# A change to a kernel

A Trainium2 kernel in raw Bass. Each change is traced through the code before it is run; then its result is given, and at the end why.

## The inputs

From the reference program:

~~~python
D_MODEL = 4096
BATCH = 1
SEQ = 512
DEPTH = 1
N_MEM = 256
D_MIX = D_MODEL
HEAD_DIM = 128
ATT_WIDTH = D_MIX // 2
ATT_HEADS = ATT_WIDTH // HEAD_DIM
ATT_KV_HEADS = 4
KV_WIDTH = ATT_KV_HEADS * HEAD_DIM
WINDOW = 128
BLOCK = 128
ROPE_THETA = 500000.0
ROT_DIM = HEAD_DIM // 4
LRU_WIDTH = D_MIX // 4
LRU_BLOCKS = 8
LRU_BLOCK_DIM = LRU_WIDTH // LRU_BLOCKS
CONV_WIDTH = 4
CONV_PAD = (2, 1)
LRU_C = 8.0
MEM_HEADS = 4
MEM_WIDTH = D_MIX // 4
MEM_HEAD_DIM = MEM_WIDTH // MEM_HEADS
EPS = 1e-6
SPLIT_WIDTHS = [ATT_WIDTH, KV_WIDTH, KV_WIDTH, LRU_WIDTH, MEM_WIDTH, ATT_WIDTH, LRU_WIDTH, MEM_WIDTH]
IN_WIDTH = sum(SPLIT_WIDTHS)
kernel_name = "hymba_bidir_swa_rglru_memxattn"
_drawn_inputs = setup_inputs
def setup_inputs(seed: int = 0) -> dict:
    key = jax.random.key(seed)
    ks = jax.random.split(key, 20)
    f32 = jnp.float32
    nrm = lambda k, shape, scale: jax.random.normal(k, shape, f32) * scale
    gain = lambda k, shape: 1.0 + 0.1 * jax.random.normal(k, shape, f32)
    u = jax.random.uniform(ks[11], (DEPTH, 2, LRU_WIDTH), f32, 0.9, 0.999)
    a0 = jnp.power(u, 1.0 / LRU_C)
    lam = jnp.log(a0) - jnp.log1p(-a0)
    return {
        "x": nrm(ks[0], (BATCH, SEQ, D_MODEL), 1.0),
        "mem": nrm(ks[1], (BATCH, N_MEM, D_MODEL), 1.0),
        "pre_norm_gain": gain(ks[2], (DEPTH, D_MODEL)),
        "w_in": nrm(ks[3], (DEPTH, D_MODEL, IN_WIDTH), D_MODEL ** -0.5),
        "att_sink": nrm(ks[4], (DEPTH, ATT_HEADS), 0.5),
        "conv_w": nrm(ks[5], (DEPTH, CONV_WIDTH, LRU_WIDTH), CONV_WIDTH ** -0.5),
        "conv_b": nrm(ks[6], (DEPTH, LRU_WIDTH), 0.02),
        "lru_w_a": nrm(ks[7], (DEPTH, 2, LRU_BLOCKS, LRU_BLOCK_DIM, LRU_BLOCK_DIM), LRU_BLOCK_DIM ** -0.5),
        "lru_b_a": nrm(ks[8], (DEPTH, 2, LRU_WIDTH), 0.02),
        "lru_w_x": nrm(ks[9], (DEPTH, 2, LRU_BLOCKS, LRU_BLOCK_DIM, LRU_BLOCK_DIM), LRU_BLOCK_DIM ** -0.5),
        "lru_b_x": nrm(ks[10], (DEPTH, 2, LRU_WIDTH), 0.02),
        "lru_lambda": lam,
        "mem_norm_gain": gain(ks[12], (DEPTH, D_MODEL)),
        "w_mem_kv": nrm(ks[13], (DEPTH, D_MODEL, 2 * MEM_WIDTH), D_MODEL ** -0.5),
        "att_out_gain": gain(ks[14], (DEPTH, ATT_WIDTH)),
        "lru_out_gain": gain(ks[15], (DEPTH, LRU_WIDTH)),
        "mem_out_gain": gain(ks[16], (DEPTH, MEM_WIDTH)),
        "w_out": nrm(ks[17], (DEPTH, D_MIX, D_MODEL), D_MIX ** -0.5),
        "post_norm_gain": gain(ks[18], (DEPTH, D_MODEL)),
    }
def setup_inputs(seed=0):
    import zlib
    import numpy as np
    out = dict(_drawn_inputs(seed))
    spreads = {}
    factors = {'att_sink': 8.0, 'lru_b_a': 38.373, 'lru_b_x': 23.35}
    for name, (base, spread) in spreads.items():
        noise = np.random.default_rng([zlib.crc32(name.encode()), seed]).standard_normal(out[name].shape)
        drawn = base * np.exp(spread * noise) if base else spread * noise
        out[name] = __import__('jax').numpy.asarray(drawn.astype(out[name].dtype))
    for name, factor in factors.items():
        out[name] = (out[name] * factor).astype(out[name].dtype)
    return out
~~~

## The kernel

This version passes the check below. Parts that the changes do not touch are left out, as marked.

~~~python
from contextlib import ExitStack, contextmanager
import numpy as np
import concourse.bass as bass
from concourse import mybir
F32 = mybir.dt.float32
F32R = mybir.dt.float32r
ALU = mybir.AluOpType
ACT = mybir.ActivationFunctionType
AX = mybir.AxisListType
P = 128
D_MODEL = 4096
SEQ = 512
N_MEM = 256
EPS = 1e-6
KT = D_MODEL // P
NT = 4
BW = NT * P
SB = SEQ // P
MB = N_MEM // P
HEADS = 16
# ... lines 21 to 23 left out
MEM_D = 256
MEM_SCALE = float(MEM_D) ** -0.5
# ... lines 26 to 29 left out
FIRST = 1
B_XLRU, B_K, B_V, B_Q, B_QMEM, B_Z, B_OUT, B_END = 4, 6, 7, 8, 12, 14, 22, 30
B_LRU, B_ATT, B_MEMATT = 6, 10, 14
RAW = 4
MEM_RAW = 8
B_MEM_END = 4
# ... lines 36 to 41 stand in the diff
PT_FIRST = (0, 1, 4, 7)
PT_AT = (0, 2, 5, 8)
G_MEM, G_PRE, G_OUT, N_GAINS = 0, 32, 64, 96
PAR = 88
C_CONVW, C_CONVB, C_BA, C_BX, C_LAM = 0, 32, 40, 56, 72
def hymba(nc, x, mem, pre_g, w_in, sink, conv_w, conv_b, w_a, b_a, w_x, b_x, lam, mem_g, w_mem,
          g_att, g_lru, g_mem, w_out, post_g, rope_cos, rope_sin, band_mask, identity, out):
    ctx = ExitStack()
    with ctx:
        def sem(name):
            return ctx.enter_context(nc.semaphore(name))
        used = {}
        def at(offset, name, shape, dt=F32):
            used[name] = offset + 32 * ((int(np.prod(shape[1:])) + 7) // 8)
            return nc.alloc_sbuf_tensor_at(name, shape, dt, offset=offset)
        class Region:
            def __init__(self, start, end):
                self.now, self.end = start, end
            def __call__(self, name, shape, dt=F32):
                t = at(self.now, name, shape, dt)
# ... lines 62 to 77 left out
        W = Region(LO + KT * SEQ * 4, top)
# ... lines 79 to 90 left out
        stage = W("stage", [P, NT, SEQ])
        sq_acc = W("sq_acc", [P, SEQ])
        sq_tmp = W("sq_tmp", [P, SEQ])
        at_side = W.now
        R = Region(at_side, top)
# ... lines 96 to 103 left out
        R.now = at_side + 20480
        m_rms = R("m_rms", [P, N_MEM])
        w_more = R("w_more", [P, MEM_RAW - RAW, BW])
        R = Region(at_side, top)
        r_bc = R("r_bc", [P, 3, SEQ])
        at_late = R.now
# ... lines 110 to 112 left out
        at_mixer = R.now
        R = Region(at_mixer, top)
# ... lines 115 to 124 left out
        R = Region(at_mixer, top)
        q_at, k_at, v_at = R.now, R.now + SEQ * 4, R.now + SEQ * 8
# ... lines 127 to 129 left out
        q_lo = at(q_at, "q_lo", [P, SEQ], F32R)
        k_lo = at(k_at, "k_lo", [P, SEQ], F32R)
        v_lo = at(v_at, "v_lo", [P, SEQ], F32R)
        R.now += 32
# ... lines 134 to 136 left out
        k_hi = R("k_hi", [P, SEQ], F32R)
        v_hi = R("v_hi", [P, SEQ], F32R)
        probs = R("probs", [P, 2, 3 * P])
        pt_hi = R("pt_hi", [P, 10, P], F32R)
# ... lines 141 to 158 stand in the diff
        g_hi = R("g_hi", [P, 2, SEQ], F32R)
        g_lo = R("g_lo", [P, 2, SEQ], F32R)
        o_buf = R("o_buf", [P, 2, SB, BW])
        post_row = R("post_row", [P, BW])
        o_ss = R("o_ss", [P, SB, 8])
        x_end = at(at_late, "x_end", [P, D_MODEL // 2])
        G = [ctx.enter_context(nc.psum_tensor(f"gemm{n}", [P, SEQ], F32)) for n in range(NT)]
        X = [ctx.enter_context(nc.psum_tensor(f"side{n}", [P, SEQ], F32)) for n in range(4)]
        def scratch(name, shape, dt=F32):
            return nc.dram_tensor(name, shape, dt, kind="Internal").ap()
        kvT = scratch("kvT", [4 * BW, N_MEM])
        projT = scratch("projT", [10 * BW, SEQ])
        yT = scratch("yT", [D_MODEL, SEQ])
# ... lines 172 to 178 left out
        proj_stored, y_stored, g_stored = sem("proj_stored"), sem("y_stored"), sem("g_stored")
# ... lines 180 to 193 left out
        scored, row_max, max_neg, sink_diff = (sem(n) for n in ("scored", "row_max", "max_neg", "sink_diff"))
# ... lines 195 to 197 left out
        y_out, y_sq, y_acc, y_free = sem("y_out"), sem("y_sq"), sem("y_acc"), sem("y_free")
        l_zero, l_xin, l_win, conv = (sem(n) for n in ("l_zero", "l_xin", "l_win", "conv"))
        l_mm, l_sig, l_exp, l_asq, l_ix = (sem(n) for n in ("l_mm", "l_sig", "l_exp", "l_asq", "l_ix"))
        l_neg, l_mult, l_b, l_scan, l_sum = (sem(n) for n in ("l_neg", "l_mult", "l_b", "l_scan", "l_sum"))
        mq_in, mk_in, mv_in = sem("mq_in"), sem("mk_in"), sem("mv_in")
        mq_hid, mq_lod, mk_hid, mk_lod = (sem(n) for n in ("mq_hid", "mq_lod", "mk_hid", "mk_lod"))
# ... lines 204 to 210 stand in the diff
        y_in = [sem(f"y_in{i}") for i in range(4)]
        acc_zero, post_in, o_sq, o_out = (sem(n) for n in ("acc_zero", "post_in", "o_sq", "o_out"))
        o_stored, o_free = sem("o_stored"), sem("o_free")
        passed = sem("passed")
# ... lines 215 to 217 left out
        def f32(ap):
            return ap.bitcast(F32)
# ... lines 220 to 223 left out
        def column(tile, i):
            return tile[:, i:i + 1] if isinstance(i, int) else tile[:, bass.ds(i, 1)]
        def m_lo_tile(k):
            return m_lo[:, k, :]
        def raw_slot(B, k, mem=False):
            if mem or (isinstance(B, int) and B < B_MEM_END):
# ... lines 230 to 240 left out
        def _(sp):
# ... lines 242 to 304 left out
            def lru_loads(B):
                def go(k):
                    for i, s in enumerate(TILE_AT):
                        if k == s:
                            t = (B - B_LRU) * 2 + i
                            sp.wait_ge(l_zero, 2)
                            sp.wait_ge(proj_stored, 64 * B - 64)
                            sp.wait_ge(conv, FIRST + 4 * t)
                            sp.dma_start(l_in[:, 2:2 + SEQ], projT[bass.ds(t * P, P), :]).then_inc(l_xin, 16)
# ... lines 314 to 323 left out
            def att_loads(B):
                def go(k):
                    g = B - B_ATT
                    if k == 0:
                        sp.wait_ge(proj_stored, 64 * B_Q)
# ... lines 329 to 331 left out
                        sp.wait_ge(scored, FIRST + 16 * g)
                        sp.dma_start(k_raw[:, :], projT[bass.ds(g * P + 2 * BW, P), :]).then_inc(k_in, 16)
                    for i, s in enumerate(HEAD_AT):
                        if k == (1 if i == 0 else HEAD_AT[i - 1] + 9):
                            if i == 0:
                                sp.wait_ge(proj_stored, 64 * B - 64)
                            sp.wait_ge(scored, FIRST + 16 * g + 4 * i)
                            sp.dma_start(q_raw[:, :], projT[bass.ds(g * BW + (4 * BW + i * P), P), :])\
                              .then_inc(q_in, 16)
                    if k == 3:
                        sp.wait_ge(pv_done, FIRST + 4 * g)
                        sp.dma_start(v_raw[:, :], projT[bass.ds(g * P + 3 * BW, P), :]).then_inc(v_in, 16)
                return go
            with sp.Fori(B_ATT, B_ATT + 2) as B:
                w_block(B, w_in, B - B_Q, att_loads(B))
            with sp.Fori(B_ATT + 2, B_MEMATT) as B:
                w_block(B, w_in, B - 4, att_loads(B))
            def mem_loads(k):
                for h, s in enumerate(MEMHEAD_AT):
# ... lines 351 to 369 stand in the diff
                    n = k - 9
                    if 0 <= n < NT:
                        if n == 0:
                            sp.wait_ge(y_stored, 16 * 32)
                        sp.wait_ge(g_mul, FIRST + 4 * (B - 15) + n)
                        if not (isinstance(B, int) and B == 15):
                            sp.wait_ge(g_norm, FIRST + 4 * (B - 15))
                        sp.wait_ge(g_lod, FIRST + 4 * (B - 15))
                        sp.dma_start(g_y[:, n, :], yT[bass.ds((B - 15) * BW + n * P, P), :]).then_inc(gy_in[n], 16)
                return go
            with sp.Fori(B_Z + 1, B_OUT - 1) as B:
                w_block(B, w_in, B - 4, gate_loads(B))
            def y_load(t):
                sp.wait_ge(unit_done, 32 * (B_OUT - 1) + t + 1)
                sp.wait_ge(g_stored, 128 * (t // NT + 1))
# ... lines 385 to 409 left out
            def fin_load(j, loaded):
# ... lines 411 to 414 left out
                sp.dma_start(o_fin[:, :, j * BW:(j + 1) * BW],
                             o_rows[:, j * BW:(j + 1) * BW].rearrange("(b p) n -> p b n", p=P)).then_inc(loaded, 16)
# ... lines 417 to 433 left out
        def _(pe):
# ... lines 435 to 455 left out
            def after_gate(B):
                def wait(n):
                    pe.wait_ge(z_held, 4 * (B - 1 - B_Z) + n + 1)
# ... lines 459 to 526 left out
            def attention(B):
                g = B - B_ATT
                def scores(h, i):
# ... lines 530 to 538 left out
                    pe.matmul(s, q_lo[:, q], k_hi[:, kk], start=False, stop=True).then_inc(scored, 1)
                def turn(h, i):
                    pe.wait_ge(normed, 4 * h + i + 1)
                    if i < 2:
                        pe.wait_ge(pt_lod, FIRST + 4 * h)
                        pe.wait_ge(y_sq, FIRST + LRU_TILES + h)
# ... lines 545 to 563 left out
                def go(k):
                    if k == 1:
# ... lines 566 to 568 left out
                        pe.wait_ge(y_sq, FIRST + LRU_TILES + 4 * g)
# ... lines 570 to 600 left out
            def mem_attention(k):
                if k == 0:
                    pe.wait_ge(y_acc, FIRST + 24)
# ... lines 604 to 606 left out
                for h, s in enumerate(MEMHEAD_AT):
                    if k == s + 9:
                        mem_values(h)
                for h, s in enumerate(MEMHEAD_AT):
                    if k == s + 1:
                        pe.wait_ge(mv_in, 16 * h + 16)
                        if h:
                            pe.wait_ge(mp_lod, 2 * h)
                        else:
                            pe.wait_ge(r_sqrt, 2)
                        for b in range(MB):
                            for t in range(2):
                                tr = pe.transpose(X[2][:, (2 * b + t) * P:(2 * b + t + 1) * P],
                                                  mv_raw[:, t * N_MEM + b * P:t * N_MEM + (b + 1) * P], ident[:, :])
                        tr.then_inc(mv_trd, 1)
# ... lines 622 to 628 stand in the diff
                            for t in range(2):
                                kk = slice(t * N_MEM, (t + 1) * N_MEM)
                                pe.matmul(o, mq_hi[:, t, q], mk_hi[:, kk], start=(i % 2 == 0 and t == 0), stop=False,
                                          skip_group_check=True)
                                pe.matmul(o, mq_hi[:, t, q], mk_lo[:, kk], start=False, stop=False,
                                          skip_group_check=True)
                                mm = pe.matmul(o, mq_lo[:, t, q], mk_hi[:, kk], start=False,
                                               stop=(t == 1), skip_group_check=True)
                            if i % 2:
                                mm.then_inc(m_scored, 1)
                    if k == s + 7:
                        pe.wait_ge(m_norm, SB * h + SB)
                        pe.wait_ge(mv_lod, h + 1)
                        for b in range(MB):
# ... lines 643 to 645 left out
                            tr.then_inc(mp_trd, 1)
            def mem_values(h):
                pe.wait_ge(mp_lod, 2 * h + 2)
                pe.wait_ge(m_exp, SB * h + SB)
                for t in range(2):
                    for b in range(MB):
                        v = slice(b * MEM_D + t * P, b * MEM_D + (t + 1) * P)
                        pe.matmul(X[t][:, :], mv_hi[:, v], mpt_hi[:, b, :], start=(b == 0), stop=False)
                        pe.matmul(X[t][:, :], mv_hi[:, v], mpt_lo[:, b, :], start=False, stop=False)
                        mm = pe.matmul(X[t][:, :], mv_lo[:, v], mpt_hi[:, b, :], start=False, stop=(b == MB - 1))
# ... lines 656 to 664 stand in the diff
                gemm(B, u_hi, u_lo_tile, bank_free=after_gate(B))
            def y_ready(k):
                if k % 8 == 0:
                    pe.wait_ge(y_in[k // 8], 256)
# ... lines 669 to 694 left out
        def _(act):
            start_counts(act, l_sig, x_ev, y_sq)
            def split(B, k):
# ... lines 698 to 701 left out
                act.copy(w_hi[:, k % RING, :], raw).then_inc(hi_ready, 1)
# ... lines 703 to 706 left out
            def evac(B, width=SEQ):
                for n in (0, 2):
                    act.wait_ge(tile_done, 3 * B + n + 1)
                    act.copy(stage[:, n, 0:width], G[n][:, 0:width]).then_inc(act_evac, 1)
            def body(B, side=None, before=None, evacuate=evac):
                for j in range(LEAD, KT + LEAD):
                    b, k = (B, j) if j < KT else (B + 1, j - KT)
                    if before:
                        before(j)
                    if not (isinstance(B, int) and B == B_END - 1 and j >= KT):
                        split(b, k)
                    if side:
                        side(j - LEAD)
                evacuate(B)
            def proj_evac(B, width=SEQ):
                act.wait_ge(proj_stored, 64 * B)
# ... lines 723 to 728 left out
            act.copy(gains[:, :], X[2][:, 0:N_GAINS]).then_inc(par_ready, 1)
# ... lines 730 to 747 left out
            def second_side(t):
                if t < 8 and t % 2 == 0:
                    x_square(4 + t // 2)
                if t == 9:
                    act.wait_ge(par_tr, 2)
                    act.copy(par[:, :], X[3][:, 0:PAR]).then_inc(par_ready, 1)
# ... lines 754 to 769 left out
            body(3, x_out(3), before=lambda j: u_part(j - KT) if j >= KT else None,
                 evacuate=lambda B: proj_evac(B, N_MEM))
# ... lines 772 to 777 left out
            with act.Fori(B_LRU, B_ATT) as B:
                def lru(t):
                    for i, s in enumerate(TILE_AT):
# ... lines 781 to 788 left out
                        for d in range(2):
                            if t == s + 7 + d:
                                act.wait_ge(l_scan, FIRST + 2 * T)
                                act.wait_ge(y_sq, FIRST + T)
# ... lines 793 to 800 left out
                        if t == s + 15:
                            act.wait_ge(l_sum, T + 1)
                            act.wait_ge(y_acc, FIRST + T)
                            act.activation(sq_tmp[:, :], l_y[:, :], ACT.Square).then_inc(y_sq, 1)
                body(B, lru, evacuate=proj_evac)
            def attention(B):
                g = B - B_ATT
                def go(t):
                    if t == 0:
                        act.wait_ge(k_in, 16 * g + 16)
                        act.wait_ge(l_sum, LRU_TILES)
                        act.wait_ge(scored, FIRST + 16 * g)
                        act.copy(k_hi[:, :], k_raw[:, :]).then_inc(k_hid, 1)
                    if t == 2:
                        act.wait_ge(v_trd, FIRST + g + 1)
                        act.wait_ge(pv_done, FIRST + 4 * g)
                        act.copy(v_hi[:, :], X[2][:, :]).then_inc(v_hid, 1)
                    for i, s in enumerate(HEAD_AT):
                        h = 4 * g + i
                        if t == s + 8:
                            act.wait_ge(pv_done, FIRST + h + 1)
                            act.wait_ge(y_free, FIRST + LRU_TILES + h)
                            act.copy(y_sb[:, :], X[2][:, :]).then_inc(y_out, 1)
                            act.wait_ge(y_acc, FIRST + LRU_TILES + h)
                            act.activation(sq_tmp[:, :], X[2][:, :], ACT.Square).then_inc(y_sq, 1)
                    for i, s in enumerate(HEAD_AT):
                        h = 4 * g + i
                        if t == s:
                            act.wait_ge(q_in, 16 * h + 16)
                            act.wait_ge(scored, FIRST + 4 * h)
                            act.copy(q_hi[:, :], q_raw[:, :]).then_inc(q_hid, 1)
                        for pair in range(2):
                            if t == s + 1 + 3 * pair:
                                act.wait_ge(max_neg, 2 * h + pair + 1)
# ... lines 835 to 839 left out
                                act.wait_ge(sink_diff, 2 * h + pair + 1)
                                act.activation(srow[:, 16:18], srow[:, 12:14], ACT.Exp).then_inc(sink_exp, 1)
                            if t == s + 3 + 3 * pair:
                                for b in (2 * pair, 2 * pair + 1):
# ... lines 844 to 846 left out
                                    act.copy(pt_hi[:, PT_FIRST[b]:PT_FIRST[b] + 2 * nk - 1:2, :],
# ... lines 848 to 850 left out
            with act.Fori(B_ATT, B_MEMATT) as B:
                body(B, attention(B), evacuate=proj_evac)
            def rms(which, bank, width):
                act.wait_ge(r_sum, which + 1)
                act.activation(r_bc[:, which, :], X[bank][:, :], ACT.Sqrt, bias=eps[:, :],
                               scale=1.0 / width).then_inc(r_sqrt, 1)
            def sigmoids(B):
                for n in range(NT):
                    if n < NT - 1:
                        act.wait_ge(tile_done, 3 * B + n + 1)
                    else:
                        act.wait_ge(unit_done, 32 * B + 32)
# ... lines 863 to 869 stand in the diff
                if t == 0:
                    rms(0, 2, 2048.0)
                    rms(1, 3, 1024.0)
                for h, s in enumerate(MEMHEAD_AT):
# ... lines 874 to 884 stand in the diff
                        act.wait_ge(m_scored, 2 * h)
                        act.copy(mk_hi[:, :], mk_raw[:, :]).then_inc(mk_hid, 1)
                        act.wait_ge(mv_trd, h + 1)
                        act.wait_ge(m_pv, 2 * h)
# ... lines 889 to 897 stand in the diff
                            act.wait_ge(mp_trd, 2 * h)
                            act.activation(mp[:, i, :], X[i // 2][:, (i % 2) * N_MEM:(i % 2 + 1) * N_MEM], ACT.Exp,
                                           bias=mrow[:, 4 + i:5 + i], scale=MEM_SCALE,
                                           accum_out=mrow[:, 8 + i:9 + i]).then_inc(m_exp, 1)
                    if t == s + 7:
                        for b in range(MB):
                            act.wait_ge(mp_trd, 2 * h + b + 1)
                            act.wait_ge(m_pv, 2 * h)
                            act.copy(mpt_hi[:, b, :], X[2 + b][:, :]).then_inc(mp_hid, 1)
            body(B_MEMATT, mem_attention, evacuate=sigmoids)
            def gates(B, late=None):
                def go(t):
                    if late:
                        late(t)
                    if t >= 6 and t % 2 == 0 and t < 6 + 2 * NT:
                        n = (t - 6) // 2
                        at_g = 4 * (B - 1 - B_Z) + n
                        act.wait_ge(g_mul, FIRST + at_g + 1)
                        if n >= 2:
                            act.wait_ge(g_stored, 128 * (B - 1 - B_Z) + 32 * (n - 1))
                        else:
# ... lines 919 to 925 stand in the diff
                o = B - B_OUT
                for n in range(SB):
                    act.wait_ge(o_out, 4 * o + n + 1)
                    act.wait_ge(g_mul, FIRST + 32)
                    if not (isinstance(B, int) and B == B_OUT):
                        act.wait_ge(o_sq, 4 * o)
                    act.activation(stage[:, n, :], G[n][:, :], ACT.Square,
                                   accum_out=column(o_ss[:, n, :], o)).then_inc(o_sq, 1)
            body(B_OUT, gates(B_OUT), evacuate=out_squares)
            with act.Fori(B_OUT + 1, B_END - 1) as B:
                body(B, evacuate=out_squares)
            body(B_END - 1, evacuate=out_squares)
# ... lines 938 to 941 left out
        def _(dve):
            start_counts(dve, conv, g_lod, g_mul, g_norm, k_lod, l_neg, l_scan, pt_lod,
                         q_lod, row_max)
            def split(B, k):
                dve.wait_ge(hi_ready, 32 * B + k + 1)
                dve.tensor_tensor(w_lo[:, k % RING, :], raw_slot(B, k)[0], f32(w_hi[:, k % RING, :]),
                                  ALU.subtract).then_inc(lo_ready, 1)
# ... lines 949 to 952 left out
            def evac(B, width=SEQ):
                for n in (1, 3):
# ... lines 955 to 958 left out
                    dve.tensor_copy(stage[:, n, 0:width], G[n][:, 0:width]).then_inc(dve_evac, 1)
            def body(B, side=None, before=None, evacuate=evac):
                for j in range(LEAD, KT + LEAD):
                    b, k = (B, j) if j < KT else (B + 1, j - KT)
                    if before:
                        before(j)
                    if not (isinstance(B, int) and B == B_END - 1 and j >= KT):
                        split(b, k)
                    if side:
                        side(j - LEAD)
                evacuate(B)
            def proj_evac(B, width=SEQ):
                dve.wait_ge(proj_stored, 64 * B)
# ... lines 972 to 974 left out
            def m_part(t):
                dve.wait_ge(m_hid, t + 1)
                dve.scalar_tensor_tensor(m_lo[:, t, :], X[t % 4][:, 0:N_MEM], gains[:, G_MEM + t:G_MEM + t + 1],
                                         f32(m_hi[:, t, :]), ALU.mult, ALU.subtract).then_inc(m_lod, 1)
# ... lines 979 to 981 left out
            def mem_stats(t):
# ... lines 983 to 988 left out
                if t == 29:
# ... lines 990 to 993 left out
                    dve.tensor_tensor(m_mv[:, :, 0], m_mv[:, :, 0], m_mv[:, :, 0], ALU.mult).then_inc(m_stat, 1)
# ... lines 995 to 1005 left out
            body(0, mem_stats, lambda j: m_part(j) if j < KT else None, lambda B: proj_evac(B, N_MEM))
            def x_stats(t):
                if t == 3:
                    dve.wait_ge(m_spread, 1)
                    dve.tensor_copy(m_rms[:, :], X[0][:, 0:N_MEM]).then_inc(m_rms_set, 1)
                if t == 30:
# ... lines 1012 to 1014 left out
                    dve.tensor_scalar(x_rstd[:, :], x_rstd[:, :], 1.0 / D_MODEL, EPS, ALU.mult, ALU.add)\
# ... lines 1016 to 1019 left out
            body(1, x_stats, evacuate=lambda B: proj_evac(B, N_MEM))
            body(2, evacuate=lambda B: proj_evac(B, N_MEM))
            body(3, before=lambda j: u_part(j - KT) if j >= KT else None,
                 evacuate=lambda B: proj_evac(B, N_MEM))
# ... lines 1024 to 1031 stand in the diff
                    dve.stream_shuffle(rot[:, :], stage[0:ROT, n, :], halves).then_inc(swapped, 1)
            cd = [0]
            def step(ins):
                cd[0] += 1
                ins.then_inc(cd_dve, 1)
                dve.wait_ge(cd_dve, cd[0])
            def decay(t):
                lam_c = par[:, C_LAM:C_LAM + 16]
                e, z, z2, s = tiny[:, 0:16], tiny[:, 16:32], tiny[:, 32:48], cdec[:, :]
                if t == 10:
                    dve.wait_ge(par_ready, 2)
                    step(dve.tensor_scalar(s, lam_c, -1.0, None, ALU.mult))
                    step(dve.tensor_tensor(e, lam_c, s, ALU.max))
                if t == 16:
# ... lines 1046 to 1048 left out
                    step(dve.tensor_tensor(z, z, e, ALU.mult))
                    step(dve.tensor_tensor(z2, z, z, ALU.mult))
# ... lines 1051 to 1061 left out
            def lru(B, rope=None):
                def go(t):
                    if rope is not None:
                        rope_swap(B, rope, t)
                    for i, s in enumerate(TILE_AT):
                        T = 2 * (B - B_LRU) + i
                        for d in range(2):
                            if t == s + 12 + d:
                                dve.wait_ge(l_b, FIRST + 2 * T + d + 1)
                                o, a, v = l_h[:, d, :], l_a[:, d, :], l_n[:, d, :]
                                if d == 0:
                                    dve.tensor_tensor_scan(o, a, v, 0.0, ALU.mult, ALU.add).then_inc(l_scan, 1)
# ... lines 1074 to 1076 left out
                        if t == s + 14:
                            dve.wait_ge(l_scan, FIRST + 2 * T + 2)
                            dve.wait_ge(y_free, FIRST + T)
                            dve.wait_ge(y_sq, FIRST + T)
                            dve.tensor_tensor(l_y[:, :], l_h[:, 0, :], l_h[:, 1, :], ALU.add).then_inc(l_sum, 1)
                        if t == s:
# ... lines 1083 to 1085 left out
                            dve.tensor_scalar(xc[:, :], l_in[:, 0:SEQ], par[:, bass.ds(T + C_CONVW, 1)],
                                              par[:, bass.ds(T + C_CONVB, 1)], ALU.mult, ALU.add).then_inc(conv, 1)
                        for j in range(1, 4):
                            if t == s + j:
                                dve.wait_ge(conv, FIRST + 4 * T + j)
                                dve.scalar_tensor_tensor(xc[:, :], l_in[:, j:j + SEQ],
                                                         par[:, bass.ds(T + (C_CONVW + 8 * j), 1)], xc[:, :],
                                                         ALU.mult, ALU.add).then_inc(conv, 1)
                        if t == s + 9:
                            for d in range(2):
                                dve.wait_ge(l_asq, 2 * T + d + 1)
                                dve.wait_ge(l_exp, 4 * T + 2 * d + 2)
                                dve.scalar_tensor_tensor(l_n[:, d, :], l_n[:, d, :], 1.0, l_t[:, d, :], ALU.add,
                                                         ALU.mult).then_inc(l_neg, 1)
# ... lines 1100 to 1103 left out
            def attention(B, rope):
                g = B - B_ATT
                def go(t):
                    if rope:
                        rope_swap(B, g + 2, t)
                    if t == 0:
                        dve.wait_ge(k_hid, g + 1)
                        dve.tensor_tensor(k_lo[:, :], k_raw[:, :], f32(k_hi[:, :]), ALU.subtract).then_inc(k_lod, 1)
                        dve.wait_ge(const_in, 32)
                        dve.tensor_copy(sink4[:, :], sinks[:, bass.ds(4 * g, 4)]).then_inc(sink_set, 1)
                    if t == 2:
                        dve.wait_ge(v_hid, g + 1)
                        dve.tensor_tensor(v_lo[:, :], X[2][:, :], f32(v_hi[:, :]), ALU.subtract).then_inc(v_lod, 1)
                    for i, s in enumerate(HEAD_AT):
# ... lines 1118 to 1122 left out
                        for pair in range(2):
                            if t == s + 3 + 3 * pair:
                                for b in (2 * pair, 2 * pair + 1):
# ... lines 1126 to 1128 left out
                                    dve.tensor_tensor(pt_lo[:, slots, :],
                                                      X[2 + b % 2][:, 0:nk * P].rearrange("p (j q) -> p j q", q=P),
                                                      f32(pt_hi[:, slots, :]), ALU.subtract).then_inc(pt_lod, 1)
                            if t == s + 1 + 3 * pair - pair:
                                sk = sink4[:, i:i + 1]
                                dve.wait_ge(sink_set, g + 1)
                                for e in range(2):
# ... lines 1136 to 1138 left out
                                    dve.wait_ge(scored, FIRST + 4 * h + b + 1)
# ... lines 1140 to 1147 left out
                                dve.wait_ge(row_max, FIRST + 4 * h + 2 * pair + 2)
                                dve.tensor_scalar(srow[:, 4:6], srow[:, 0:2], -1.0, None, ALU.mult)\
                                   .then_inc(max_neg, 1)
                                dve.wait_ge(max_neg, 2 * h + pair + 1)
                                dve.tensor_scalar(srow[:, 12:14], srow[:, 4:6], sk, None, ALU.add)\
                                   .then_inc(sink_diff, 1)
                            if t == s + 2 + 3 * pair:
                                dve.wait_ge(exped, 4 * h + 2 * pair + 2)
                                dve.wait_ge(sink_exp, 2 * h + pair + 1)
                                dve.tensor_tensor(srow[:, 18:20], srow[:, 8:10], srow[:, 16:18], ALU.add)\
                                   .then_inc(denom, 1)
                                dve.wait_ge(denom, 2 * h + pair + 1)
                                dve.reciprocal(srow[:, 20:22], srow[:, 18:20]).then_inc(recip, 1)
                                dve.wait_ge(recip, 2 * h + pair + 1)
# ... lines 1162 to 1169 left out
            def hold(B):
                for n in range(NT):
                    dve.wait_ge(sig_done, 4 * (B - B_Z) + n + 1)
                    dve.tensor_tensor(stage[:, n, :], stage[:, n, :], G[n][:, :], ALU.mult).then_inc(z_held, 1)
            def rms(which):
                dve.wait_ge(r_sqrt, which + 1)
                dve.reciprocal(r_bc[:, which, :], r_bc[:, which, :]).then_inc(r_ready, 1)
            def mem_attention(t):
                if t == 0:
                    rms(0)
                    rms(1)
                for h, s in enumerate(MEMHEAD_AT):
                    if t == s + 1:
                        dve.wait_ge(mk_hid, h + 1)
                        dve.tensor_tensor(mk_lo[:, :], mk_raw[:, :], f32(mk_hi[:, :]), ALU.subtract)\
                           .then_inc(mk_lod, 1)
                        dve.wait_ge(mv_hid, h + 1)
                        dve.tensor_tensor(mv_lo[:, :], X[2][:, :], f32(mv_hi[:, :]), ALU.subtract)\
                           .then_inc(mv_lod, 1)
# ... lines 1189 to 1195 stand in the diff
                            dve.wait_ge(m_scored, 2 * h + i + 1)
                            dve.reduce_max(mrow[:, 2 * i:2 * i + 2],
                                           X[i][:, :].rearrange("p (b m) -> p b m", b=2), AX.X).then_inc(m_max, 1)
                            dve.wait_ge(m_max, 2 * h + i + 1)
                            dve.tensor_scalar(mrow[:, 4 + 2 * i:6 + 2 * i], mrow[:, 2 * i:2 * i + 2], -MEM_SCALE,
                                              None, ALU.mult).then_inc(m_neg, 1)
                    if t == s + 6:
# ... lines 1203 to 1205 left out
                        for i in range(SB):
                            dve.tensor_scalar(mp[:, i, :], mp[:, i, :], mrow[:, 12 + i:13 + i], None, ALU.mult)\
                               .then_inc(m_norm, 1)
                    if t == s + 7:
                        dve.wait_ge(y_stored, 16 * 24)
                        for b in range(MB):
                            dve.wait_ge(mp_hid, 2 * h + b + 1)
                            dve.tensor_tensor(mpt_lo[:, b, :], X[2 + b][:, :], f32(mpt_hi[:, b, :]), ALU.subtract)\
                               .then_inc(mp_lod, 1)
            body(B_MEMATT, mem_attention, evacuate=hold)
            def gates(B, which, late=None):
                def go(t):
                    if late:
                        late(t)
                    if t >= 5 and t < 5 + 2 * NT:
                        n = (t - 5) // 2
                        at_g = 4 * (B - 1 - B_Z) + n
                        if t % 2 == 1:
                            dve.wait_ge(gy_in[n], 16 * (B - B_Z))
                            dve.wait_ge(r_ready, which + 1)
                            dve.scalar_tensor_tensor(g_y[:, n, :], g_y[:, n, :],
                                                     gains[:, bass.ds(at_g + G_OUT, 1)] if not isinstance(B, int)
                                                     else gains[:, at_g + G_OUT:at_g + G_OUT + 1],
                                                     r_bc[:, which, :], ALU.mult, ALU.mult).then_inc(g_norm, 1)
                            dve.wait_ge(g_norm, FIRST + at_g + 1)
                            dve.wait_ge(z_held, at_g + 1)
                            dve.tensor_tensor(g_y[:, n, :], g_y[:, n, :], stage[:, n, :], ALU.mult)\
                               .then_inc(g_mul, 1)
                        else:
                            dve.wait_ge(g_hid, at_g + 1)
# ... lines 1236 to 1242 stand in the diff
                body(B, gates(B, 1), evacuate=hold)
            body(B_OUT - 1, gates(B_OUT - 1, 2), evacuate=hold)
            def out_rows(B, buffer=None):
                def go(_):
                    o = B - B_OUT
                    for n in range(SB):
# ... lines 1249 to 1252 left out
                        if n == 0:
                            dve.wait_ge(post_in, 16 * o + 16)
                            if buffer is not None and not (isinstance(B, int) and B == B_OUT):
                                dve.wait_ge(o_free, o)
                        dst = o_fin[:, n, 7 * BW:8 * BW] if buffer is None else o_buf[:, buffer, n, :]
                        dve.tensor_tensor(dst, G[n][:, :], post_row[:, :], ALU.mult).then_inc(o_out, 1)
                return go
            body(B_OUT, gates(B_OUT, 2), evacuate=out_rows(B_OUT, 0))
            with dve.Fori(0, 3) as pair:
# ... lines 1262 to 1272 left out
            for h in range(2):
                for c in range(SB):
# ... lines 1275 to 1278 left out
                    dve.scalar_tensor_tensor(o_fin[:, c, cols], o_fin[:, c, cols], tiny[:, 16 + c:17 + c],
                                             x_part, ALU.mult, ALU.add).then_inc(f_done, 1)
        @block.gpsimd
        def _(pool):
            start_counts(pool, l_b, l_ix, y_acc, y_free, o_free, rope_done)
# ... lines 1284 to 1293 stand in the diff
                        pool.tensor_tensor(v, v, m_rms[:, :], ALU.mult).then_inc(kv_scaled, 1)
                        pool.wait_ge(kv_scaled, 4 * B + n + 1)
                    if rope is not None:
                        r = 4 * rope + n
                        pool.wait_ge(swapped, r + 1)
                        pool.tensor_tensor(rot[:, :], rot[:, :], rope_s[:, :], ALU.mult).then_inc(rope_mul, 1)
                        v = stage[0:ROT, n, :]
                        pool.tensor_tensor(v, v, rope_c[:, :], ALU.mult).then_inc(rope_mul, 1)
                        pool.wait_ge(rope_mul, 2 * r + 2)
                        pool.tensor_tensor(v, v, rot[:, :], ALU.add).then_inc(rope_done, 1)
                        pool.wait_ge(rope_done, FIRST + r + 1)
                    pool.dma_start(dst(n), stage[:, n, 0:width]).then_inc(proj_stored, 16)
            def kv_rows(B):
                return lambda n: kvT[bass.ds(B * BW + n * P, P), :]
            def proj_rows(B):
                return lambda n: projT[bass.ds((B - 4) * BW + n * P, P), :]
            pool.wait_ge(m_rms_set, 1)
            store(0, kv_rows(0), N_MEM)
# ... lines 1312 to 1330 left out
            def lru_tile(T):
                for d in range(2):
                    pool.wait_ge(l_sig, FIRST + 4 * T + d + 3)
                    pool.wait_ge(conv, FIRST + 4 * T + 4)
                    pool.tensor_tensor(l_i[:, d, :], l_i[:, d, :], xc[:, :], ALU.mult).then_inc(l_ix, 1)
                for d in range(2):
                    pool.wait_ge(l_exp, 4 * T + 2 * d + 1)
                    pool.wait_ge(l_scan, FIRST + 2 * T)
                    pool.tensor_tensor(l_n[:, d, :], l_a[:, d, :], l_a[:, d, :], ALU.mult).then_inc(l_asq, 1)
                for d in range(2):
                    pool.wait_ge(l_mult, 2 * T + d + 1)
                    pool.wait_ge(l_ix, FIRST + 2 * T + d + 1)
                    pool.tensor_tensor(l_n[:, d, :], l_n[:, d, :], l_i[:, d, :], ALU.mult).then_inc(l_b, 1)
                pool.wait_ge(l_sum, T + 1)
                pool.dma_start(yT[bass.ds(T * P + 16 * P, P), :], l_y[:, :]).then_inc(y_stored, 16)
                pool.wait_ge(y_sq, FIRST + T + 1)
                pool.wait_ge(y_acc, FIRST + T)
                pool.tensor_tensor(r_bc[:, 1, :], r_bc[:, 1, :], sq_tmp[:, :], ALU.add).then_inc(y_acc, 1)
                pool.wait_ge(y_stored, 16 * T + 16)
                pool.sem_inc(y_free, 1)
            with pool.Fori(0, 2) as pair:
# ... lines 1352 to 1359 stand in the diff
                pool.dma_start(yT[bass.ds(h * P, P), :], y_sb[:, :]).then_inc(y_stored, 16)
                pool.wait_ge(y_sq, FIRST + LRU_TILES + h + 1)
                pool.wait_ge(y_acc, FIRST + LRU_TILES + h)
                pool.tensor_tensor(sq_acc[:, :], sq_acc[:, :], sq_tmp[:, :], ALU.add).then_inc(y_acc, 1)
# ... lines 1364 to 1381 stand in the diff
                    for part, made, dst in ((g_hi, g_hid, gT_hi), (g_lo, g_lod, gT_lo)):
                        pool.wait_ge(made, (FIRST if made is g_lod else 0) + 4 * z + n + 1)
                        pool.sem_inc(passed, 1)
                        pool.dma_start(dst[bass.ds(z * BW + n * P, P), :], f32(part[:, n % 2, :]))\
                            .then_inc(g_stored, 16)
                    pool.wait_ge(g_stored, 128 * z + 32 * n + 32)
            def out_store(o, buffer):
                pool.wait_ge(o_out, 4 * o + 4)
                pool.sem_inc(passed, 1)
                pool.dma_start(o_rows[:, bass.ds(o * BW, BW)].rearrange("(b p) n -> p b n", p=P),
# ... lines 1392 to 1394 left out
            with pool.Fori(0, 3) as pair:
                out_store(2 * pair, 0)
                out_store(2 * pair + 1, 1)
# ... lines 1398 to 1426 left out
~~~

## The check

Each version is built for the chip and then run in the instruction-level simulator with its race detector on. The run must end, and the outputs must be finite and agree with the reference within bounds. A version can fail by a data race, a semaphore race, a deadlock, NaN or inf, wrong values, a read of memory that it has not written, or a refusal by the build. The simulator fills memory that was never written with NaN and refuses most reads of bytes that still belong to an earlier tile.

## Change 1, to the kernel above

~~~diff
--- before.py
+++ after.py
@@ -36,6 +36,7 @@
 RING = 4
 LEAD = 3
 HEAD_AT = (1, 8, 15, 22)
+SWAP_AT = (1, 4, 12, 18)
 TILE_AT = (0, 16)
 MEMHEAD_AT = (1, 8, 15, 22)
 BAND = [(max(i - 1, 0), min(i + 1, SB - 1) - max(i - 1, 0) + 1) for i in range(SB)]
@@ -141,18 +142,20 @@
         pt_lo = R("pt_lo", [P, 10, P], F32R)
         y_sb = R("y_sb", [P, SEQ])
         R = Region(at_late, top)
-        mq_raw = R("mq_raw", [P, SEQ])
+        mq_raw = R("mq_raw", [P, 2, SEQ])
         mk_raw = R("mk_raw", [P, 2 * N_MEM])
+        mq_lo = at(at_late, "mq_lo", [P, 2, SEQ], F32R)
+        mk_lo = at(at_late + 2 * SEQ * 4, "mk_lo", [P, 2 * N_MEM], F32R)
+        assert R.now == at_mixer
         mv_raw = R("mv_raw", [P, 2 * N_MEM])
         mrow = R("mrow", [P, 16])
         mq_hi = R("mq_hi", [P, 2, SEQ], F32R)
-        mq_lo = R("mq_lo", [P, 2, SEQ], F32R)
         mk_hi = R("mk_hi", [P, 2 * N_MEM], F32R)
-        mk_lo = R("mk_lo", [P, 2 * N_MEM], F32R)
         mv_hi = R("mv_hi", [P, MB * MEM_D], F32R)
         mv_lo = R("mv_lo", [P, MB * MEM_D], F32R)
         mp = R("mp", [P, SB, N_MEM])
         mpt_hi = R("mpt_hi", [P, MB, SEQ], F32R)
+        m_y = R("m_y", [P, 2, SEQ])
         mpt_lo = R("mpt_lo", [P, MB, SEQ], F32R)
         R = Region(at_late, top)
         g_y = R("g_y", [P, NT, SEQ])
@@ -204,7 +207,7 @@
         mv_trd, mv_hid, mv_lod = sem("mv_trd"), sem("mv_hid"), sem("mv_lod")
         m_scored, m_max, m_neg, m_exp, m_rec, m_norm = (
             sem(n) for n in ("m_scored", "m_max", "m_neg", "m_exp", "m_rec", "m_norm"))
-        mp_trd, mp_hid, mp_lod, m_pv = (sem(n) for n in ("mp_trd", "mp_hid", "mp_lod", "m_pv"))
+        mp_trd, mp_hid, mp_lod, m_pv, my_sq = (sem(n) for n in ("mp_trd", "mp_hid", "mp_lod", "m_pv", "my_sq"))
         r_sum, r_sqrt, r_ready = sem("r_sum"), sem("r_sqrt"), sem("r_ready")
         gy_in = [sem(f"gy_in{n}") for n in range(NT)]
         g_norm, g_mul, g_hid, g_lod = (sem(n) for n in ("g_norm", "g_mul", "g_hid", "g_lod"))
@@ -351,19 +354,20 @@
                     at0 = s + 4
                     if k == at0:
                         sp.wait_ge(proj_stored, 64 * (13 + min(h, 1)))
-                        sp.wait_ge(mk_lod, h)
+                        if h:
+                            sp.wait_ge(m_scored, 2 * h)
+                        else:
+                            sp.wait_ge(scored, FIRST + 4 * HEADS)
                         sp.dma_start(mk_raw[:, :].rearrange("p (t m) -> p t m", t=2),
                                      kvT[h * MEM_D:(h + 1) * MEM_D, :].rearrange("(t p) m -> p t m", p=P))\
                           .then_inc(mk_in, 16)
-                        sp.wait_ge(mv_trd, h)
+                        if h:
+                            sp.wait_ge(mv_trd, h)
                         sp.dma_start(mv_raw[:, :].rearrange("p (t m) -> p t m", t=2),
                                      kvT[2 * BW + h * MEM_D:2 * BW + (h + 1) * MEM_D, :]
                                      .rearrange("(t p) m -> p t m", p=P)).then_inc(mv_in, 16)
-                    for t in range(2):
-                        if k == at0 + 2 * t + (1 if t else 0):
-                            sp.wait_ge(mq_lod, 2 * h + t)
-                            sp.dma_start(mq_raw[:, :], projT[8 * BW + (2 * h + t) * P:8 * BW + (2 * h + t + 1) * P, :])\
-                              .then_inc(mq_in, 16)
+                        sp.dma_start(mq_raw[:, :, :], projT[8 * BW + h * MEM_D:8 * BW + (h + 1) * MEM_D, :]
+                                     .rearrange("(t p) n -> p t n", p=P)).then_inc(mq_in, 16)
             w_block(B_MEMATT, w_in, 10, mem_loads)
             def gate_loads(B):
                 def go(k):
@@ -622,7 +626,7 @@
                     if k == s + 4:
                         pe.wait_ge(mk_lod, h + 1)
                         pe.wait_ge(mq_lod, 2 * h + 2)
-                        pe.wait_ge(y_sq, FIRST + 24 + 2 * h)
+                        pe.wait_ge(y_out, HEADS + 2 * h)
                         for i in range(SB):
                             o = X[i // 2][:, (i % 2) * N_MEM:(i % 2 + 1) * N_MEM]
                             q = slice(i * P, (i + 1) * P)
@@ -656,9 +660,8 @@
                     mm.then_inc(m_pv, 1)
             gemm(B_MEMATT, u_hi, u_lo_tile, at_unit=mem_attention)
             def mem_norm(k):
-                if k == 2:
+                if k == 8:
                     pe.wait_ge(y_acc, FIRST + 32)
-                    pe.wait_ge(y_sq, FIRST + 32)
                     out_norm(2, r_bc[:, 2, :], 2)
             gemm(B_Z + 1, u_hi, u_lo_tile, bank_free=after_gate(B_Z + 1), at_unit=mem_norm)
             with pe.Fori(B_Z + 2, B_OUT) as B:
@@ -863,7 +866,6 @@
                     if n == 0:
                         if isinstance(B, int) and B == B_Z:
                             act.wait_ge(proj_stored, 64 * 14)
-                            act.wait_ge(y_stored, 16 * 32)
                         act.wait_ge(g_mul, FIRST + 4 * (B - B_Z))
                     act.activation(stage[:, n, :], G[n][:, :], ACT.Sigmoid).then_inc(sig_done, 1)
             def mem_attention(t):
@@ -874,11 +876,10 @@
                     if t == s + 9:
                         for d in range(2):
                             act.wait_ge(m_pv, 2 * h + d + 1)
-                            act.wait_ge(proj_stored, 64 * 14)
-                            act.wait_ge(y_stored, 16 * (24 + 2 * h + d))
-                            act.copy(stage[:, 2, :], X[d][:, :]).then_inc(y_out, 1)
-                            act.wait_ge(y_acc, FIRST + 24 + 2 * h + d)
-                            act.activation(sq_tmp[:, :], X[d][:, :], ACT.Square).then_inc(y_sq, 1)
+                            if h and d == 0:
+                                act.wait_ge(y_stored, 16 * (24 + 2 * h))
+                                act.wait_ge(y_acc, FIRST + 24 + 2 * h)
+                            act.copy(m_y[:, d, :], X[d][:, :]).then_inc(y_out, 1)
                 for h, s in enumerate(MEMHEAD_AT):
                     if t == s + 1:
                         act.wait_ge(mk_in, 16 * h + 16)
@@ -889,9 +890,9 @@
                         act.copy(mv_hi[:, :], X[2][:, :]).then_inc(mv_hid, 1)
                     for d in range(2):
                         if t == s + 1 + 2 * d:
-                            act.wait_ge(mq_in, 16 * (2 * h + d) + 16)
+                            act.wait_ge(mq_in, 16 * h + 16)
                             act.wait_ge(m_scored, 2 * h)
-                            act.copy(mq_hi[:, d, :], mq_raw[:, :]).then_inc(mq_hid, 1)
+                            act.copy(mq_hi[:, d, :], mq_raw[:, d, :]).then_inc(mq_hid, 1)
                     if t == s + 5:
                         for i in range(SB):
                             act.wait_ge(m_neg, 2 * h + i // 2 + 1)
@@ -919,7 +920,7 @@
                             act.wait_ge(g_stored, 128 * (B - 1 - B_Z))
                         act.copy(g_hi[:, n % 2, :], g_y[:, n, :]).then_inc(g_hid, 1)
                 return go
-            body(B_Z + 1, gates(B_Z + 1, lambda t: rms(2, 2, 1024.0) if t == 2 else None), evacuate=sigmoids)
+            body(B_Z + 1, gates(B_Z + 1, lambda t: rms(2, 2, 1024.0) if t == 8 else None), evacuate=sigmoids)
             with act.Fori(B_Z + 2, B_OUT) as B:
                 body(B, gates(B), evacuate=sigmoids)
             def out_squares(B):
@@ -1024,8 +1025,9 @@
             body(B_XLRU, before=lambda j: u_part(j) if j < KT else None, evacuate=proj_evac)
             halves = [(i + ROT // 2) % ROT for i in range(ROT)]
             def rope_swap(B, r, t):
-                n = t - 1
-                if 0 <= n < NT:
+                for n in range(NT):
+                    if t != SWAP_AT[n]:
+                        continue
                     dve.wait_ge(act_evac if n % 2 == 0 else dve_evac, 2 * (B - 1) + n // 2 + 1)
                     dve.wait_ge(rope_done, FIRST + 4 * r + n)
                     dve.sem_inc(passed, 1)
@@ -1189,7 +1191,7 @@
                     for d in range(2):
                         if t == s + 1 + 2 * d:
                             dve.wait_ge(mq_hid, 2 * h + d + 1)
-                            dve.tensor_tensor(mq_lo[:, d, :], mq_raw[:, :], f32(mq_hi[:, d, :]), ALU.subtract)\
+                            dve.tensor_tensor(mq_lo[:, d, :], mq_raw[:, d, :], f32(mq_hi[:, d, :]), ALU.subtract)\
                                .then_inc(mq_lod, 1)
                     if t == s + 4:
                         for i in range(2):
@@ -1236,7 +1238,7 @@
                             dve.tensor_tensor(g_lo[:, n % 2, :], g_y[:, n, :], f32(g_hi[:, n % 2, :]),
                                               ALU.subtract).then_inc(g_lod, 1)
                 return go
-            body(B_Z + 1, gates(B_Z + 1, 0, lambda t: rms(2) if t == 2 else None), evacuate=hold)
+            body(B_Z + 1, gates(B_Z + 1, 0, lambda t: rms(2) if t == 8 else None), evacuate=hold)
             with dve.Fori(B_Z + 2, B_Z + 5) as B:
                 body(B, gates(B, 0), evacuate=hold)
             with dve.Fori(B_Z + 5, B_Z + 7) as B:
@@ -1284,10 +1286,10 @@
             pool.memset(sq_acc[:, :], 0.0).then_inc(acc_zero, 1)
             def copied(B, n):
                 pool.wait_ge(dve_evac if n % 2 else act_evac, 2 * B + n // 2 + 1)
-            def store(B, dst, width=SEQ, rope=None):
-                if not (isinstance(B, int) and B == 0):
+            def store(B, dst, width=SEQ, rope=None, tiles=range(NT)):
+                if 0 in tiles and not (isinstance(B, int) and B == 0):
                     pool.wait_ge(proj_stored, 64 * B)
-                for n in range(NT):
+                for n in tiles:
                     copied(B, n)
                     if width == N_MEM:
                         v = stage[:, n, 0:width]
@@ -1352,8 +1354,9 @@
                 store(2 * pair + (B_LRU - 1), proj_rows(2 * pair + (B_LRU - 1)))
                 lru_tile(4 * pair)
                 lru_tile(4 * pair + 1)
-                store(2 * pair + B_LRU, proj_rows(2 * pair + B_LRU), rope=pair)
+                store(2 * pair + B_LRU, proj_rows(2 * pair + B_LRU), rope=pair, tiles=(0, 1))
                 lru_tile(4 * pair + 2)
+                store(2 * pair + B_LRU, proj_rows(2 * pair + B_LRU), rope=pair, tiles=(2, 3))
                 lru_tile(4 * pair + 3)
             def head_out(h):
                 pool.wait_ge(y_out, h + 1)
@@ -1364,18 +1367,20 @@
                 pool.wait_ge(y_stored, 16 * (LRU_TILES + 1) + 16 * h)
                 pool.sem_inc(y_free, 1)
             with pool.Fori(B_ATT, B_MEMATT - 1) as B:
-                store(B - 1, proj_rows(B - 1), rope=B - B_ATT + 2)
-                for i in range(4):
+                for i, tiles in enumerate(((0, 1), (2,), (3,), ())):
+                    store(B - 1, proj_rows(B - 1), rope=B - B_ATT + 2, tiles=tiles)
                     head_out(4 * (B - B_ATT) + i)
             store(B_MEMATT - 2, proj_rows(B_MEMATT - 2))
             for i in range(4):
                 head_out(12 + i)
             store(B_MEMATT - 1, proj_rows(B_MEMATT - 1))
             for i in range(8):
-                pool.wait_ge(y_out, 16 + i + 1)
-                pool.dma_start(yT[(24 + i) * P:(25 + i) * P, :], stage[:, 2, :]).then_inc(y_stored, 16)
-                pool.wait_ge(y_sq, FIRST + 24 + i + 1)
+                pool.wait_ge(y_out, HEADS + i + 1)
+                v = m_y[:, i % 2, :]
+                pool.dma_start(yT[(24 + i) * P:(25 + i) * P, :], v).then_inc(y_stored, 16)
                 pool.wait_ge(y_acc, FIRST + 24 + i)
+                pool.tensor_tensor(sq_tmp[:, :], v, v, ALU.mult).then_inc(my_sq, 1)
+                pool.wait_ge(my_sq, i + 1)
                 pool.tensor_tensor(r_bc[:, 2, :], r_bc[:, 2, :], sq_tmp[:, :], ALU.add).then_inc(y_acc, 1)
             with pool.Fori(0, 8) as z:
                 for n in range(NT):
~~~

### Trace

1. Hunks in order.
 - Constants: `SWAP_AT = (1, 4, 12, 18)` is new.
 - Layout: `mq_raw` becomes `[P, 2, SEQ]`. `mq_lo` and `mk_lo` are placed over `mq_raw` and `mk_raw`. `mv_raw` moves to `at_mixer`. `m_y` is new.
 - Semaphore `my_sq` is new.
 - SP: one `mq_raw` load per head; new waits on `m_scored`/`scored`.
 - PE: `y_sq` becomes `y_out` before the scores; `mem_norm` moves from k 2 to k 8 and loses a `y_sq` wait.
 - ACT: `sigmoids` loses `y_stored`. Head outputs go to `m_y` and the Square is gone. `mq_in` counts 16 per head. `rms(2)` moves to t 8.
 - DVE: `rope_swap` timing, `mq_lo` source, `rms(2)` at t 8.
 - Pool: `store(..., tiles)`, interleaved stores, squares of `m_y` into `sq_tmp`.

2. Layout in bytes.
 - `mq_raw` is 4096 at `at_late`, and `mk_raw` is 2048 at `at_late` + 4096. `at_late + 2 * SEQ * 4` is that same address.
 - The assertion needs `at_mixer - at_late` = 6144. Lines 110 to 112 are left out. The old three raw tiles also totalled 6144.
 - From `at_mixer`: `mv_raw` to 2048, `mrow` 2112, `mq_hi` 6208, `mk_hi` 8256, `mv_hi` 10304, `mv_lo` 12352, `mp` 16448, `mpt_hi` 20544, `m_y` 24640, `mpt_lo` 28736.
 - The old list, started 6144 later by its raw tiles, is 64+4096+4096+2048+2048+2048+2048+4096+4096+4096 = 28736. The end is the same, so no space is added, given that assertion.

3. Does the in-place subtract destroy its own input too early? ACT does `act.copy(mq_hi[:, d, :], mq_raw[:, d, :]).then_inc(mq_hid, 1)`. DVE waits `mq_hid, 2 * h + d + 1` before writing `mq_lo[:, d, :]`. The other half is untouched, and each element is written at the address it was read from. `tensor_tensor` has no mode that splits one tensor over both ports, by the Trainium skill's VectorE page, so no second half is overwritten ahead. `mk_lo` waits `mk_hid, h + 1` in the same way.

4. Can the next load overwrite `mq_lo` or `mk_lo` while PE reads them? For h = 1 SP waits `m_scored, 2`. That is reached by the `i` = 3 matmul of head 0, the last in issue order, and matmuls complete in program order. The `mq` load follows that wait on SP. For h = 3 the wait is 6, met after three heads. Both DVE subtracts precede those matmuls through `mk_lod` and `mq_lod`. The old `mk_lod` wait would have been too weak here; the new one is the stronger.

5. First head against attention. `mv_raw` lies on the first 2048 bytes of the mixer region, where `q_lo` is. SP waits `scored, FIRST + 4 * HEADS` = 65, so all 64 score matmuls are done, and the reads of `q_lo` with them. `mrow`, `mq_hi` and later tiles cover `k_lo`, `v_lo` and onward. ACT waited `pv_done, FIRST + h + 1` for h = 15 at t = 30 of block 13, before any of its writes in block 14. DVE's writes follow ACT's signals. The bytes of `rot` and the rope tables would be dead at `proj_stored` 64*13, since the last rope is for block 11.

6. Could the h = 0 wait, or the h ≥ 1 waits, deadlock? `at0` is 5, 12, 19, 26. At k = 12 SP needs `m_scored` 2 from PE k = 5. That needs `mq_lod` 2 from DVE t = 4, whose splits reach j = 7. Those weights are loaded before k = 12. At k = 5 of block 14, `scored` 65 needs block 13 work, whose sides run at most to j = 34, that is block 14 k = 2. No cycle appears.

7. Counts of `mq_in`: SP adds 16 per head and ACT waits `16 * h + 16` for both halves: 16, 32, 48, 64. Rows `h * MEM_D` to +256 put heads 0 and 1 in block 12 and 2 and 3 in block 13. The waits are 64*13 for h = 0 and 64*14 after, which covers them.

8. `m_y` first write: ACT waits `m_pv`. That depends on `mp_lod`, hence on DVE's `y_stored, 16 * 24`, so even `y_sb` is out if it overlaps. Reuse at h = 1, d = 0: `y_stored` 16*26 means both DMAs of head 0 landed. The earlier stores add only 16*24, and Pool issues the store for i = 2 only after `y_out` HEADS+3, which ACT signals behind this wait, so no other increments can make up that total. `y_acc` FIRST+26 means Pool has finished the add for i = 1, and its square before that through `my_sq`. d = 1 follows d = 0 on ACT. At h = 3 the values are 16*30 and FIRST+30, consistent.

9. Pool's new square. `v` is SBUF, written before `y_out` HEADS+i+1. `y_out` is absent from ACT's `start_counts`, and attention's 16 copies bring it to 16. `sq_tmp` is rewritten only after `y_acc` FIRST+24+i, so its previous add has read it. `my_sq, i + 1` orders the add behind the square. The operands are legal, as there is no PSUM.

10. PE banks. Scores of head h rewrite X[0] and X[1]. `y_out, HEADS + 2 * h` shows that both ACT copies of head h-1 are done, and no Square reads those banks any more. For h = 0 the k = 0 wait on `y_acc` FIRST+24 already covers the attention squares.

11. Waits removed with blocks. `proj_stored` and `y_stored` guarded `stage[:, 2, :]`, which memory output no longer uses. `sigmoids` keeps `proj_stored` 64*14 before it overwrites block 13's stage. `gate_loads` still waits `y_stored` 16*32. Pool's later reads of `m_y` precede `y_acc` FIRST+32, then `r_sum`, `r_sqrt` and DVE's `rms(2)`, all before `o_buf` is written there.

12. `rms(2)` at t = 8. PE k = 8 waits only on Pool's sum. ACT does `late` before its n = 1 gate copy. DVE does `late` before waiting `g_hid` for n = 1, and `g_mul` n = 1 is not needed by `rms`. The result is used only by `which` 2 in later blocks. X[2]'s last reader is closed by `mp_lod` 8 on PE.

13. Split stores in LRU. In block 7 DVE swaps tiles at t 1, 4, 12, 18. Tile 2's swap at t = 12 waits `rope_done` FIRST+4r+2, given by tiles 0 and 1 before `lru_tile(4 * pair + 2)`. That LRU tile needs DVE t = 14 and ACT t = 15, both reachable. Then Pool ropes tile 2, DVE t = 18 gets its `rope_done`, and tile 3 follows before LRU tile 3's DVE wait at t = 25.

14. Split stores in attention. Tile 2 after `head_out(4g)` needs ACT t = 9; tile 3 after `head_out(4g+1)` needs ACT t = 16; DVE's t = 18 swap waits only tile 2. `proj_stored` still gains 64 per block, and the initial wait runs once, where `0 in tiles`. Block B's evacuation waits 64*B, so late stores still protect `stage`.

15. Weighing: no fault is found in the printed lines. The riskiest new access is the `mq_raw`/`mk_raw` load over the low parts, closed by `sp.wait_ge(m_scored, 2 * h)`; next is `m_y` reuse, closed by `y_stored` and `y_acc` together. The unseen allocations behind the layout assertion leave some doubt. The forecast is that the version passes.

Verdict before the run: it passes the check (chance of passing: 86 in 100).

### Result

The version passed the check.

## Why change 1 passed

A near version failed with a semaphore race:

~~~text
SemaphoreRace: SP (I-2021) increments semaphore 199:mq_in from 16 to 32 and is not ordered after Activation (I-11165)'s wait for it >= 16, which can be met by SP (I-2014) (incremented it to 16) and also by this update: on hardware the wait may pass after either.
~~~

From that version to this one:

~~~diff
--- before.py
+++ after.py
@@ -367,10 +367,6 @@
                                      kvT[2 * BW + h * MEM_D:2 * BW + (h + 1) * MEM_D, :]
                                      .rearrange("(t p) m -> p t m", p=P)).then_inc(mv_in, 16)
-                    for t in range(2):
-                        if k == at0 + 2 * t + (1 if t else 0):
-                            if h:
-                                sp.wait_ge(m_scored, 2 * h)
-                            sp.dma_start(mq_raw[:, t, :], projT[8 * BW + (2 * h + t) * P:8 * BW + (2 * h + t + 1) * P, :])\
-                              .then_inc(mq_in, 16)
+                        sp.dma_start(mq_raw[:, :, :], projT[8 * BW + h * MEM_D:8 * BW + (h + 1) * MEM_D, :]
+                                     .rearrange("(t p) n -> p t n", p=P)).then_inc(mq_in, 16)
             w_block(B_MEMATT, w_in, 10, mem_loads)
             def gate_loads(B):
@@ -881,7 +877,7 @@
                         for d in range(2):
                             act.wait_ge(m_pv, 2 * h + d + 1)
-                            if h:
-                                act.wait_ge(y_stored, 16 * (23 + 2 * h + d))
-                                act.wait_ge(y_acc, FIRST + 23 + 2 * h + d)
+                            if h and d == 0:
+                                act.wait_ge(y_stored, 16 * (24 + 2 * h))
+                                act.wait_ge(y_acc, FIRST + 24 + 2 * h)
                             act.copy(m_y[:, d, :], X[d][:, :]).then_inc(y_out, 1)
                 for h, s in enumerate(MEMHEAD_AT):
@@ -895,5 +891,5 @@
                     for d in range(2):
                         if t == s + 1 + 2 * d:
-                            act.wait_ge(mq_in, 16 * (2 * h + d) + 16)
+                            act.wait_ge(mq_in, 16 * h + 16)
                             act.wait_ge(m_scored, 2 * h)
                             act.copy(mq_hi[:, d, :], mq_raw[:, d, :]).then_inc(mq_hid, 1)
~~~

The place most likely to break is the count on `mq_in`. In the near version two DMAs per head each added 16: `sp.dma_start(mq_raw[:, t, :], ...)` for t = 0 and t = 1. For head 0 the printed lines put no wait on ACT's or DVE's use of the first half between them (`if h:` guards the `m_scored` wait). ACT's wait for the first half, `act.wait_ge(mq_in, 16 * (2 * h + d) + 16)`, was for 16, while the second DMA could take the semaphore from 16 to 32. The message names exactly this: SP raises `mq_in` "from 16 to 32 and is not ordered after" ACT's wait for 16. The Trainium skill's DMA page gives the chip's reason: up to 16 engines add their parts separately, so two DMAs in flight on one semaphore can together reach 16 before the first has landed.

This version issues one DMA per head, `sp.dma_start(mq_raw[:, :, :], ...)`, and ACT waits `16 * h + 16`. The next head's DMA follows `sp.wait_ge(m_scored, 2 * h)`. PE reaches that count after `mq_lod, 2 * h`, which follows DVE's `mq_hid` wait, and ACT signals `mq_hid` only after passing its `mq_in` waits. So each increment follows every wait for the earlier value.

The replaced kernel's `sp.wait_ge(mq_lod, 2 * h + t)` gave the same order between its single-half loads.

The trace in hindsight. Steps 4 and 7 hold the deciding facts: one load per head behind `m_scored`, and waits of 16, 32, 48, 64. Step 7 checks only the totals and never asks whether a later increment could meet an earlier wait, which is the near version's fault; step 4 treats the `m_scored` wait as protection of bytes alone.

Step 5's 65 is 1 + 64 and recounts correctly. Step 2's end of 28736 recounts correctly.

Steps 2 and 5 rest partly on left-out allocations; the pass settles the assertion and the simulator's view of overlaps. Step 8's `y_stored` 16*26 and FIRST+26 agree with the code.

To carry over. When a change alters how many DMAs feed one semaphore, check that each later DMA is issued only after every wait for the earlier count has passed, or after the increments which that count covers have arrived, as well as that the totals match.
